# A change to a kernel

A Trainium2 kernel in raw Bass. Each change is traced through the code before it is run; then its result is given, and at the end why.

## The inputs

From the reference program:

~~~python
D_MODEL = 1024
BATCH = 1
SEQ = 256
DEPTH = 1
MIX_WIDTH = D_MODEL
N_MLSTM_HEADS = 4
MLSTM_HEAD_DIM = 128
MLSTM_WIDTH = N_MLSTM_HEADS * MLSTM_HEAD_DIM
N_SB_HEADS = 8
SB_HEAD_DIM = 64
SB_WIDTH = N_SB_HEADS * SB_HEAD_DIM
CONV_WIDTH = 4
MLSTM_CHUNK = 128
SB_BLOCK = 128
PROJ_WIDTH = 4 * MLSTM_WIDTH + 2 * N_MLSTM_HEADS + 3 * SB_WIDTH
PROJ_SPLITS = (2 * MLSTM_WIDTH, 3 * MLSTM_WIDTH, 4 * MLSTM_WIDTH,
               4 * MLSTM_WIDTH + N_MLSTM_HEADS, 4 * MLSTM_WIDTH + 2 * N_MLSTM_HEADS)
MEM_TOKENS = 256
N_XATTN_HEADS = 4
XATTN_HEAD_DIM = D_MODEL // N_XATTN_HEADS
PEER_HEADS = 8
PEER_N_KEYS = 128
PEER_N_EXPERTS = PEER_N_KEYS * PEER_N_KEYS
PEER_TOPK = 16
PEER_QUERY_DIM = 256
PEER_HALF = PEER_QUERY_DIM // 2
PEER_CHUNK = 128
EPS = 1e-6
DEPTH_2 = 2
N_META = 16
D_CONV = 512
CONV_A_WIDTH = 3
DN_HEADS = 4
DN_HEAD_DIM = 128
DN_DIM = DN_HEADS * DN_HEAD_DIM
DN_CONV_WIDTH = 4
DN_CHUNK = 64
D_MIX = D_CONV + DN_DIM
SWA_HEADS = 16
SWA_KV_HEADS = 4
def setup_inputs(seed=0):
    out = dict(first_inputs(seed))
    for name, value in second_inputs(seed + 1).items():
        if name != "x":
            out[name + "_2"] = value
    return out
def setup_inputs(seed=0):
    import zlib
    import numpy as np
    out = dict(_drawn_inputs(seed))
    spreads = {}
    factors = {'conv_b': 2.932,
     'igate_b': 64.0,
     'mlstm_norm_g': 3.519,
     'sb_norm_g': 3.438,
     'xattn_norm_g': 8.0,
     'mem_norm_g': 8.0,
     'ffn_norm_g': 7.608,
     'dn_norm_w_2': 3.315,
     'swa_q_norm_w_2': 8.0,
     'swa_k_norm_w_2': 8.0,
     'swa_sinks_2': 8.0}
    for name, (base, spread) in spreads.items():
        noise = np.random.default_rng([zlib.crc32(name.encode()), seed]).standard_normal(out[name].shape)
        drawn = base * np.exp(spread * noise) if base else spread * noise
        out[name] = __import__('jax').numpy.asarray(drawn.astype(out[name].dtype))
    for name, factor in factors.items():
        out[name] = (out[name] * factor).astype(out[name].dtype)
    return out
~~~

## The kernel

This version passes the check below. Parts that the changes do not touch are left out, as marked.

~~~python
from contextlib import ExitStack
import numpy as np
import concourse.bass as bass
from concourse import mybir
F32 = mybir.dt.float32
F32R = mybir.dt.float32r
U32 = mybir.dt.uint32
BF16 = mybir.dt.bfloat16
ALU = mybir.AluOpType
ACT = mybir.ActivationFunctionType
AX = mybir.AxisListType
P = 128
T1 = 256
T2 = 272
D = 1024
NC = 8
# ... lines 17 to 28 left out
CON = [("ident", 128), ("o1024", 128), ("eps", 1), ("o128", 128), ("bd64", 128), ("ltri", 128), ("ones", 128),
# ... lines 30 to 32 left out
    at, out = 0, {}
# ... lines 34 to 39 left out
STREAM = [("w_in", 14, 8, 256), ("wkv", 8, 8, 256), ("w_out", 4, 8, 256),
          ("wq", 4, 8, 256), ("wo", 4, 8, 256), ("pq", 8, 8, 256),
# ... lines 42 to 52 left out
N_PQ = PLACE[("pq", 0)]
# ... lines 54 to 57 left out
class Dry:
# ... lines 59 to 61 left out
    scalar_tensor_tensor = tensor_tensor_scan = reciprocal = reduce_max = reduce_sum = step
# ... lines 63 to 71 left out
    def up(self, *key):
        assert self.marks.get(key, (self.sem,))[0] is self.sem
        self.n += 1
        self.marks[key] = (self.sem, self.n)
        self.ends[self.name] = (self.sem, self.n)
        return self.sem, 1
    def at(self, *key):
        return self.marks[key] if self.final else self.marks.get(key, (self.sem, 0))
    def now(self):
        return self.sem, self.n
    def end(self, name):
        return self.ends.get(name, (self.sem, 0)) if self.final else (self.sem, 0)
    def wait_ge(self, sem, value):
        if value and self.passed.get(sem.name, 0) < value:
            self.passed[sem.name] = value
            self.e.wait_ge(sem, value)
# ... lines 88 to 107 left out
def build(nc, d):
    top = ExitStack()
    with top:
        def sbuf(ctx, name, shape, dt=F32):
            return ctx.enter_context(nc.sbuf_tensor(name, shape, dt))
        def sem(name):
            return top.enter_context(nc.semaphore(name))
        T = Lane({s: sem(f"tensor_{s}") for s in STAGES})
        V = Lane({s: sem(f"vector_{s}") for s in STAGES})
        A = Lane({s: sem(f"scalar_{s}") for s in STAGES})
        G = Lane({s: sem(f"gpsimd_{s}") for s in STAGES})
        S = Lane({})
# ... lines 120 to 126 left out
        rsb = sbuf(top, "rsb", [P, T2])
# ... lines 128 to 136 left out
        sc = sbuf(zero, "sc", [P, 2, 16, P])
        memT, qk = (sc[:, i, :, :].rearrange("p (c x) b -> p c (x b)", x=2) for i in range(2))
# ... lines 139 to 166 left out
        with ExitStack() as ph:
            qpb = [sbuf(ph, f"qp{i}", [P, 2, T1]) for i in range(2)]
# ... lines 169 to 184 left out
            sm = sbuf(ph, "sm", [P, 2])
# ... lines 186 to 247 left out
        eps = C("eps")
# ... lines 249 to 261 left out
        def act(out, in_, func, bias=0.0, scale=1.0, accum=None):
            if accum is None:
                return A.e.activation(out, in_, func, bias=bias, scale=scale)
            return A.e.activation(out, in_, func, bias=bias, scale=scale, accum_out=accum)
# ... lines 266 to 318 left out
        PJ = ([("w_in", i, j) for i in MIXED for j in range(2)] + [("wkv", i, j) for i in range(8) for j in range(2)]
              + [(name, i, j) for name in ("w_out", "wq", "wo", "pq") for i in range(8 if name == "pq" else 4) for j in range(2)])
# ... lines 321 to 329 left out
        def pbank(name, i, j):
            return B[PBANK[name, i, j][0]]
        def proj(name, i, j, rhs, width, ready):
# ... lines 333 to 336 left out
            project(name, i, j, pbank(name, i, j)[:, 0:width], rhs, width, ready)
# ... lines 338 to 347 left out
        def proj_tok(name, i, j, lhs, block, last, ready):
# ... lines 349 to 351 left out
            w, o, was = weights(n), pbank(name, i, j)[0:ln, 0:f], PBANK[name, i, j][1]
# ... lines 353 to 364 left out
        def root_scalar(key, width, bank, rs=rsb):
            A.wait_ge(*T.at(key, "sum"))
            act(rs[:, 0:width], bank[:, 0:width], ACT.Sqrt, bias=eps).then_inc(*A.up(key, "root"))
# ... lines 368 to 372 left out
        def norm_of_vector(key, width, rs=rsb):
            V.wait_ge(*A.at(key, "root"))
            V.e.reciprocal(rs[:, 0:width], rs[:, 0:width]).then_inc(*V.up(key, "rs"))
            V.wait_ge(*V.now())
# ... lines 377 to 387 left out
        def sum_tensor(key, width, bank, sq=sqT):
            T.wait_ge(*G.at(key, "acc"))
            mm(bank[:, 0:width], [(C("o1024"), sq[:, 0, 0:width])]).then_inc(*T.up(key, "sum"))
        def columns_tensor(key, blocks, bank, rs=rsb):
            T.wait_ge(*V.at(key, "rs"))
            for n, (s, ln) in enumerate(blocks):
                ins = mm(bank[0:ln, 300 + n:301 + n], [(rs[0:1, s:s + ln], C("ones")[0:1, 0:1])])
            ins.then_inc(*T.up(key, "col"))
        def scaled_vector(to, bank, key, width, rs=rsb, np_=P):
            V.wait_ge(*V.at(key, "rs"))
            return V.e.tensor_tensor(to, bank, rs[0:np_, 0:width], ALU.mult)
# ... lines 399 to 529 left out
        def mlstm_vector(h, s):
# ... lines 531 to 550 left out
            elif s == 10:
                V.wait_ge(*V.at("m1", h))
                V.e.reciprocal(e0, e0).then_inc(*V.up("m2", h))
# ... lines 554 to 560 left out
            elif s == 16:
                V.wait_ge(*A.at("lroot", h))
                V.e.reciprocal(ea[:, 0:T1], ea[:, 0:T1]).then_inc(*V.up("rroot", h))
                V.wait_ge(*V.now())
                stt(mixed[:, h, :], e0, vcol("ml_g", h), ea[:, 0:T1], ALU.mult, ALU.mult).then_inc(*V.up("mix", h))
        def mlstm_scalar(h, s):
# ... lines 567 to 575 left out
            elif s == 15:
                A.wait_ge(*T.at("lR", h))
                act(ea[:, 0:T1], b1[:, 0:T1], ACT.Sqrt, bias=eps).then_inc(*A.up("lroot", h))
        def stick_tensor(h, s):
            a, z, b, p, lo, hi = stick_bufs(h)
            if s == 0:
                T.wait_ge(*V.at("ev", "w_in", 8 + p // 2, p % 2))
                T.wait_ge(*V.at("ev", "w_in", 10 + p // 2, p % 2))
                if h < 4:
                    T.wait_ge(*(A.at("lroot", 1 + h // 2) if h % 2 else V.at("num", 1 + h // 2)))
                    if h == 2:
                        T.wait_ge(*A.at("nm", "root"))
# ... lines 588 to 608 left out
        def stick_vector(h, s):
# ... lines 610 to 630 left out
            elif s == 15 and h % 2:
                V.wait_ge(*A.at("sroot", h))
                V.e.reciprocal(z[:, 0:T1], z[:, 0:T1]).then_inc(*V.up("sroot", h))
                V.wait_ge(*V.now())
                stt(mixed[:, 4 + p, :], qs[:, p, :], vcol("sb_g", p), z[:, 0:T1], ALU.mult, ALU.mult).then_inc(*V.up("mix", 4 + p))
        def stick_scalar(h, s):
# ... lines 637 to 653 left out
            elif s == 14 and h % 2:
                A.wait_ge(*T.at("sR", h))
                act(z[:, 0:T1], b[:, 0:T1], ACT.Sqrt, bias=eps).then_inc(*A.up("sroot", h))
        def add_x_vector(name, i, j, width):
# ... lines 658 to 660 left out
            V.e.tensor_tensor(x, pbank(name, i, j)[:, 0:width], x, ALU.add).then_inc(*V.up("ev", name, i, j))
        def pre1_vector(c):
# ... lines 663 to 667 left out
            scaled_vector(pre[:, k, 3:3 + T1], pbank("w_in", i, j)[:, 0:T1], "n1", T1).then_inc(*V.up("ev", "w_in", i, j))
# ... lines 669 to 690 left out
        def values1_scalar(i):
            A.wait_ge(*V.at("n1", "col"))
            for j in range(2):
                A.wait_ge(*T.at("pj", "w_in", i, j))
                act(vtok[:, j, (i - 4) * 256:(i - 4) * 256 + 256], pbank("w_in", i, j)[:, 0:256], ACT.Copy,
# ... lines 696 to 699 left out
        def outs1_vector(i):
            for j in range(2):
                V.wait_ge(*T.at("pj", "w_in", i, j))
                scaled_vector(og[:, 2 * (i - 6) + j, :], pbank("w_in", i, j)[:, 0:T1], "n1", T1).then_inc(*V.up("ev", "w_in", i, j))
        def mix1_vector():
# ... lines 705 to 716 left out
            norm_of_vector("n1", T1)
# ... lines 718 to 727 left out
            V.e.tensor_tensor(li, b[0:4, 0:T1], rsb[0:4, 0:T1], ALU.mult).then_inc(*V.up("gate_raw", 0))
            V.e.tensor_tensor(tmp, b[0:4, T1:2 * T1], rsb[0:4, 0:T1], ALU.mult).then_inc(*V.up("gate_raw", 1))
# ... lines 730 to 763 left out
            for x in MIX:
# ... lines 765 to 776 left out
                if x[0] == "nm":
                    if x[1] == 1:
                        norm_of_vector("nm", T1, rsm)
# ... lines 780 to 785 left out
                if name == "w_in" and i < 12:
                    V.wait_ge(*T.at("pj", name, i, j))
                    to = (qs if i < 10 else ks)[:, 2 * (i % 2) + j, :]
                    scaled_vector(to, pbank(name, i, j)[:, 0:T1], "n1", T1).then_inc(*V.up("ev", name, i, j))
                elif name == "wkv" and i < 4:
                    V.wait_ge(*T.at("pj", name, i, j))
                    scaled_vector(kTm[:, 2 * i + j, :], pbank(name, i, j)[:, 0:T1], "nm", T1, rsm).then_inc(*V.up("ev", name, i, j))
# ... lines 793 to 801 left out
        def mix1_scalar():
# ... lines 803 to 845 left out
            for x in MIX:
# ... lines 847 to 869 left out
                if name == "w_in" and i > 11:
                    A.wait_ge(*T.at("pj", name, i, j))
                    act(vs[:, j, (i - 12) * 256:(i - 12) * 256 + 256], pbank(name, i, j)[:, 0:256], ACT.Copy,
                        scale=rcol[:, j:j + 1]).then_inc(*A.up("ev", name, i, j))
                elif name == "wkv" and i > 3:
                    A.wait_ge(*V.at("nm", "col"))
                    A.wait_ge(*T.at("pj", name, i, j))
                    act(vtm[:, j, (i - 4) * 256:(i - 4) * 256 + 256], pbank(name, i, j)[:, 0:256], ACT.Copy,
# ... lines 878 to 916 left out
        def xat_head_tensor(h, s):
            b, b2 = x_banks(h)
            if s in (0, 6):
                n = s // 6
                for i in range(2):
                    T.wait_ge(*V.at("ev", "wq", h, i))
                if s == 0 and h == 0:
                    T.wait_ge(*A.at("nx", "root"))
                if s == 6:
                    T.wait_ge(*A.at("xe", h, 0))
                mm(b[:, 0:T1], [(qT[:, 2 * h + i, n * P:n * P + P], kTm[:, 2 * h + i, :]) for i in range(2)]).then_inc(*T.up("xS", h, n))
            elif s == 13:
                T.wait_ge(*A.at("xe", h, 1))
                T.wait_ge(*V.at("xp", h, 1))
                for n in range(2):
                    for mt in range(2):
                        ins = tr(b[:, mt * T1 + n * P:mt * T1 + n * P + P], eb[2 * h + n][:, mt * P:mt * P + P], P)
                ins.then_inc(*T.up("xT", h))
            elif s in (14, 15):
                i = s - 14
                T.wait_ge(*V.at("xt", h))
                if i == 1 and h > 1:
                    T.wait_ge(*V.at("ev", "wq", 3, h - 2))
                c = 2 * h + i
                o = (b2 if i else b)[:, 0:T1]
                mm(o, [(vtm[:, mt, c * P:c * P + P], pT[h][:, mt, :]) for mt in range(2)]).then_inc(*T.up("xO", c))
        def xat_head_vector(h, s):
            b, b2 = x_banks(h)
            n, k = divmod(s, 6)
            q = xst[:, 2 * h + n, :] if n < 2 else None
            if n < 2 and k == 1:
                V.wait_ge(*T.at("xS", h, n))
                V.e.reduce_max(q[:, 0:1], b[:, 0:T1], AX.X).then_inc(*V.up("xm", h, n))
            elif n < 2 and k == 2:
                V.wait_ge(*V.at("xm", h, n))
                ts(q[:, 1:2], q[:, 0:1], -1.0 / 16.0, ALU.mult).then_inc(*V.up("xn", h, n))
            elif n < 2 and k == 4:
                V.wait_ge(*A.at("xe", h, n))
                V.e.reciprocal(q[:, 3:4], q[:, 2:3]).then_inc(*V.up("xr", h, n))
            elif n < 2 and k == 5:
                V.wait_ge(*V.at("xr", h, n))
                e = eb[2 * h + n]
                ts(e[:, :], e[:, :], q[:, 3:4], ALU.mult).then_inc(*V.up("xp", h, n))
            elif s == 13:
                V.wait_ge(*T.at("xT", h))
                V.e.tensor_copy(pT[h][:, :, :].rearrange("p a t -> p (a t)"), b[:, :]).then_inc(*V.up("xt", h))
        def xat_head_scalar(h, s):
            b, b2 = x_banks(h)
            n, k = divmod(s, 6)
            if n < 2 and k == 3:
                q = xst[:, 2 * h + n, :]
                A.wait_ge(*V.at("xn", h, n))
                act(eb[2 * h + n][:, :], b[:, 0:T1], ACT.Exp, bias=q[:, 1:2], scale=1.0 / 16.0, accum=q[:, 2:3]).then_inc(*A.up("xe", h, n))
            elif s in (15, 16):
                c = 2 * h + s - 15
                A.wait_ge(*T.at("xO", c))
                copyA(oT[:, c, :], (b2 if s == 16 else b)[:, 0:T1]).then_inc(*A.up("xo", c))
        def x_added(q, c):
            q.wait_ge(*V.at("ev", "w_out", c // 2, c % 2))
        def stage_wait(q, name):
            for other in (T, V, A, G):
                q.wait_ge(*other.end(name))
        def xat_vector():
            V.stage("xat")
            gain_vector("nx", XR, "xat_g", T1, H1, NC - 2)
            gain_vector("nx", XR, "xat_g", T1, H1, NC - 1)
            stage_wait(V, "mix1")
            for i in range(4):
                ahead(PLACE["wq", i], split_vector)
                if i == 0:
                    norm_of_vector("nx", T1)
                for j in range(2):
                    V.wait_ge(*T.at("pj", "wq", i, j))
                    scaled_vector(qT[:, 2 * i + j, :], pbank("wq", i, j)[:, 0:T1], "nx", T1).then_inc(*V.up("ev", "wq", i, j))
            for h, s in XAT:
                xat_head_vector(h, s)
            for c in range(NC):
                V.wait_ge(*A.at("ohi", c))
                V.e.tensor_tensor(H1[1][:, c, :], oT[:, c, :], H1[0][:, c, :].bitcast(F32), ALU.subtract).then_inc(*V.up("olo", c))
            for i in range(4):
                ahead(PLACE["wo", i], split_vector)
                for j in range(2):
                    add_x_vector("wo", i, j, T1)
                if i:
                    residual2_vector(2 * i - 2)
# ... lines 1002 to 1009 stand in the diff
            gain_scalar("np", XR, "ffn_g", T1, HP[0], c)
            square_scalar("np", XR, T1, c, HSQ)
        def xat_scalar():
            A.stage("xat")
            residual_scalar(NC - 2)
            residual_scalar(NC - 1)
            stage_wait(A, "mix1")
            A.e.dma_start(sub[:, :, :], d["subT"][:, :, :]).then_inc(s_sub, 16)
            for i in range(4):
                ahead(PLACE["wq", i], split_scalar)
                if i == 0:
                    root_scalar("nx", T1, B[2])
            for h, s in XAT:
                xat_head_scalar(h, s)
            A.wait_ge(*T.at("pj", "wq", 3, 1))
            for c in range(NC):
                A.wait_ge(*A.at("xo", c))
                copyA(H1[0][:, c, :], oT[:, c, :]).then_inc(*A.up("ohi", c))
            for i in range(4):
                ahead(PLACE["wo", i], split_scalar)
                if i:
                    residual2_scalar(2 * i - 2)
                    residual2_scalar(2 * i - 1)
            residual2_scalar(NC - 2)
            residual2_scalar(NC - 1)
        def xat_gpsimd():
            G.stage("xat")
            squares_gpsimd("nx", T1)
            squares_gpsimd("np", T1, HSQ)
        HSQ = memT
        EARLY = 2 * P - 50
        SQE = ytok[:, 0:8 * 144].rearrange("p (c t) -> p c t", c=NC)
        SQL = ytok[:, 1088:1088 + D].rearrange("p (c t) -> p c t", c=NC)
        def gf2(c):
            return sub[:, c, :]
        def scores_of(h):
            return [("scores", h, s) for s in range(3)]
        def choice_of(n, h):
            return [("choose", n, h, s) for s in range(19)]
        def peer_plan():
            first, second = scores_of(0), choice_of(0, 0)
            out = first + second[:7] + [("tokens",)] + second[7:11] + [("gexp", 0, 0)] + second[11:] + scores_of(1)
            todo = []
            for h in range(1, 7):
                steps = choice_of(0, h)
                todo += [("parts", h + 1)] + steps[:6] + scores_of(h + 1) + steps[6:]
            todo += choice_of(0, 7)
            for h in range(8):
                todo += choice_of(1, h)
            taken, late = {("choose", 0, 0, 18)}, []
            def pump(steps, q):
                for x in todo[:steps]:
                    if x[0] == "choose" and x[3] == 18 and late:
                        out.append(late.pop()[1])
                    out.append(x)
                    taken.add(x)
                    if x[0] == "choose" and x[3] == 10:
                        late.append((q, ("gexp",) + x[1:3]))
                del todo[:steps]
            for q in range(2 * P + LAG):
                if q < 2 * P:
                    n, e_ = divmod(q, P)
                    while ("choose", n, e_ // 16, 18) not in taken:
                        pump(1, q)
                    out.append(("u", q))
                    pump(3 if q < 16 else 2, q)
                    if q >= EARLY and (q - EARLY) % 3 == 0 and q < EARLY + 30:
                        assert not todo
                        out.append(("early", (q - EARLY) // 3))
                if q >= LAG:
                    out.append(("v", q - LAG))
                    if late and late[0][0] <= q - LAG:
                        out.append(late.pop()[1])
            return out
        PEER = peer_plan()
        def cand_jobs(n, h):
            return [(sv_[:, q, :], si[:, q, :], sc[:, n, 2 * h + q, :], s2[:, q, 0:P]) for q in range(2)]
        def final_jobs():
            return [(best[:, :], pos[:, :], cand[:, :], s2[:, 0, :])]
        def before_choice(n, h):
            return (n, h - 1) if h else (n - 1, 7)
        def choose_vector(n, h, s):
            key = ("ch", n, h)
            pv, pi = pf[:, :, :], pij[:, :, :]
            if s in (0, 6):
                if s == 0:
                    V.wait_ge(*A.at("sc", n, h))
                else:
                    V.wait_ge(*V.at(*key, "cand"))
                for q, (v, _, src, _) in enumerate(cand_jobs(n, h) if s == 0 else final_jobs()):
                    V.e.max(v[:, 0:8], src).then_inc(*V.up(*key, s, q))
            elif s in (1, 7):
                for q, (v, _, src, scr) in enumerate(cand_jobs(n, h) if s == 1 else final_jobs()):
                    V.wait_ge(*V.at(*key, s - 1, q))
                    V.e.match_replace(scr, v[:, 0:8], src, LOWEST).then_inc(*V.up(*key, s, q))
            elif s in (2, 8):
                for q, (v, ids, src, _) in enumerate(cand_jobs(n, h) if s == 2 else final_jobs()):
                    V.e.max_index(ids[:, 0:8], v[:, 0:8], src).then_inc(*V.up(*key, s, q))
            elif s in (3, 9):
                for q, (v, _, _, scr) in enumerate(cand_jobs(n, h) if s == 3 else final_jobs()):
                    V.wait_ge(*V.at(*key, s - 2, q))
                    V.e.max(v[:, 8:16], scr).then_inc(*V.up(*key, s, q))
            elif s in (4, 10):
                for q, (v, ids, _, scr) in enumerate(cand_jobs(n, h) if s == 4 else final_jobs()):
                    V.wait_ge(*V.at(*key, s - 1, q))
                    V.e.max_index(ids[:, 8:16], v[:, 8:16], scr).then_inc(*V.up(*key, s, q))
                V.wait_ge(*V.now())
                if s == 4:
                    V.e.tensor_copy(sif[:, :, :], si[:, :, :]).then_inc(*V.up(*key, "sif"))
                else:
                    V.e.tensor_tensor(gat[:, n, h, :], best[:, :], best[:, 0:1].to_broadcast([P, 16]), ALU.subtract).then_inc(*V.up(*key, "gap"))
            elif s == 5:
                V.wait_ge(*V.at(*key, 4, 1))
                a = sv_[:, 0, :].unsqueeze(2).to_broadcast([P, 16, 16])
                b_ = sv_[:, 1, :].unsqueeze(1).to_broadcast([P, 16, 16])
                V.e.tensor_tensor(cand[:, :].rearrange("p (i j) -> p i j", i=16), a, b_, ALU.add).then_inc(*V.up(*key, "cand"))
            elif s == 11:
                V.wait_ge(*V.at(*key, 10, 0))
                V.e.tensor_single_scalar(pij[:, 0, :], pos[:, :], 4, ALU.logical_shift_right).then_inc(*V.up(*key, "i"))
                V.e.tensor_single_scalar(pij[:, 1, :], pos[:, :], 15, ALU.bitwise_and).then_inc(*V.up(*key, "j"))
                V.wait_ge(*V.now())
                V.e.tensor_copy(pv, pi).then_inc(*V.up(*key, "pf"))
            elif s < 18:
                side, k = divmod(s - 12, 3)
                o3 = oneh[:, :].rearrange("p (k i) -> p k i", k=16)
                if k == 0:
                    V.wait_ge(*V.at(*key, "eid", 0) if side else V.at(*key, "pf"))
                    V.e.tensor_tensor(o3, C("iota").unsqueeze(1).to_broadcast([P, 16, 16]),
                                      pf[:, side, :].unsqueeze(2).to_broadcast([P, 16, 16]), ALU.is_equal).then_inc(*V.up(*key, "hit", side))
                elif k == 1:
                    V.wait_ge(*V.at(*key, "hit", side))
                    V.e.tensor_tensor(o3, o3, sif[:, side, :].unsqueeze(1).to_broadcast([P, 16, 16]), ALU.mult).then_inc(*V.up(*key, "pick", side))
                else:
                    V.wait_ge(*V.at(*key, "pick", side))
                    V.e.reduce_sum(eid[:, side, :], o3, AX.X).then_inc(*V.up(*key, "eid", side))
            else:
                g = gat[:, n, h, :]
                V.wait_ge(*V.at(*key, "eid", 1))
                stt(eid[:, 0, :], eid[:, 0, :], 128.0, eid[:, 1, :], ALU.mult, ALU.add).then_inc(*V.up(*key, "expert"))
                V.wait_ge(*V.now())
                V.e.tensor_copy(idx[:, n, 16 * h:16 * h + 16], eid[:, 0, :]).then_inc(*V.up("idx", n, h))
                V.wait_ge(*A.at("gexp", n, h))
                V.e.reciprocal(sm[:, 1:2], sm[:, 0:1]).then_inc(*V.up(*key, "rsum"))
                V.wait_ge(*V.now())
                ts(g, g, sm[:, 1:2], ALU.mult).then_inc(*V.up("gat", n, h))
        def peer_vector():
            V.stage("peer")
            at, n = VCOL["an0"]
# ... lines 1158 to 1169 stand in the diff
                        scaled_vector(qpb[h % 2][:, j, :], pbank("pq", h, j)[:, 0:T1], "np", T1).then_inc(*V.up("ev", "pq", h, j))
                elif x[0] == "parts":
                    ahead(N_PQ + x[1], split_vector)
                elif x[0] == "tokens":
                    columns_vector("np", TB, B[2], 0)
                elif x[0] == "choose":
                    choose_vector(*x[1:])
                elif x[0] == "u":
                    q = x[1]
                    n, e_ = divmod(q, P)
                    V.wait_ge(s_uv[q % NU], 16 * (q // NU + 1))
                    V.wait_ge(*A.at("htok", n, 1))
                    u_ = uv[q % NU][:, 0:D]
                    V.e.tensor_tensor_reduce(u_, u_, htok[:, n, :], 1.0, 0.0, ALU.mult, ALU.add, acts[:, n, e_:e_ + 1]).then_inc(*V.up("dot", q))
                elif x[0] == "early":
                    early_vector(x[1])
                elif x[0] == "v" and x[1] % P == P - 1:
                    added_vector(x[1] // P)
        def added_vector(n):
            for half in range(2):
                hs = slice(half * 512, half * 512 + 512)
                V.wait_ge(*T.at("y", n * P + P - 1, half))
                V.wait_ge(*(T.at("early") if n else T.at("htok", 1, 1)))
                V.e.tensor_copy(ytok[:, hs], B[4 + 2 * n + half][:, :]).then_inc(*V.up("ytok", n, half))
            for half in range(2):
                V.wait_ge(*T.at("yT", n, half))
                xs = XR[:, 4 * half:4 * half + 4, n * P:n * P + P]
                V.e.tensor_tensor(xs, B[half][:, :].rearrange("p (c t) -> p c t", c=4), xs, ALU.add).then_inc(*V.up("peer_x", n, half))
        def early_vector(k):
            at = VCOL["an0"][0]
            if k == 0:
                for c in range(NC):
                    ts(gf2(c), C("o1024"), vcol("fin_g", c), ALU.mult, s2=vcol("fin_g", c), op1=ALU.mult).then_inc(*V.up("gf2", 0, c))
                for c in range(NC):
                    V.wait_ge(*V.at("gf2", 0, c))
                    stt(gf2(c), C("o1024"), EPS, gf2(c), ALU.mult, ALU.add).then_inc(*V.up("gf2", 1, c))
            elif k in (1, 7):
                split_vector(N_L2 + k // 7)
            elif 1 < k < 6:
                for c in (2 * k - 4, 2 * k - 3):
                    V.wait_ge(*A.at("early", "hi", c))
                    stt(HH[1][:, c, 16:144], XR[:, c, 0:P], gfa[:, c:c + 1], HH[0][:, c, 16:144].bitcast(F32),
                        ALU.mult, ALU.subtract).then_inc(*V.up("early", "lo", c))
                    V.wait_ge(*A.at("early", "meta", c))
                    stt(HH[1][:, c, 0:16], xT[:, c, 0:16], vec[:, at + c:at + c + 1], HH[0][:, c, 0:16].bitcast(F32),
                        ALU.mult, ALU.subtract).then_inc(*V.up("early", "metalo", c))
        def early_scalar(k):
            if k in (0, 6):
                split_scalar(N_L2 + k // 6)
            elif 0 < k < 5:
                A.wait_ge(*V.at("gfa"))
                A.wait_ge(s_meta, 16)
                A.wait_ge(*V.at("peer_x", 0, 1))
                A.wait_ge(*V.at("gat", 1, 7))
                for c in (2 * k - 2, 2 * k - 1):
                    act(HH[0][:, c, 16:144], XR[:, c, 0:P], ACT.Copy, scale=gfa[:, c:c + 1]).then_inc(*A.up("early", "hi", c))
                    act(HH[0][:, c, 0:16], xT[:, c, 0:16], ACT.Copy, scale=vcol("an0", c)).then_inc(*A.up("early", "meta", c))
            elif k == 5:
                act(SQE, xT[:, :, 0:144], ACT.Square).then_inc(*A.up("early", "sq"))
        def early_tensor(k):
            if k == 7:
                T.wait_ge(*A.at("early", "sq"))
                mm(B[2][:, 16:144], [(C("o1024"), SQE[:, c, 16:144]) for c in range(NC)])
            elif k == 8:
                T.wait_ge(*V.at("gf2", 1, 7))
                mm(B[3][:, 16:144], [(gf2(c), SQE[:, c, 16:144]) for c in range(NC)])
            elif k == 9:
                mm(B[3][:, 0:16], [(C("o1024"), SQE[:, c, 0:16]) for c in range(NC)]).then_inc(*T.up("early"))
# ... lines 1238 to 1251 stand in the diff
                    A.wait_ge(*V.at("np", "col"))
                    for n in range(2):
                        for half in range(2):
                            A.wait_ge(*T.at("htok", n, half))
                            act(htok[:, n, half * 512:half * 512 + 512], B[4 + 2 * n + half][:, :], ACT.Copy,
                                scale=rcol[:, n:n + 1]).then_inc(*A.up("htok", n, half))
                elif x[0] == "gexp":
                    _, n, h = x
                    g = gat[:, n, h, :]
                    A.wait_ge(*V.at("ch", n, h, "gap"))
                    if n + h:
                        A.wait_ge(*V.at("gat", *before_choice(n, h)))
                    act(g, g, ACT.Exp, accum=sm[:, 0:1]).then_inc(*A.up("gexp", n, h))
                elif x[0] == "early":
                    early_scalar(x[1])
                elif x[0] == "v":
                    q = x[1]
                    n, e_ = divmod(q, P)
                    a_ = acts[:, n, e_:e_ + 1]
                    A.wait_ge(*V.at("dot", q))
                    act(a_, a_, ACT.Gelu).then_inc(*A.up("gelu", q))
                    A.wait_ge(*A.at("gelu", q))
                    A.wait_ge(*V.at("gat", n, e_ // 16))
                    act(a_, a_, ACT.Copy, scale=gat[:, n, e_ // 16, e_ % 16:e_ % 16 + 1]).then_inc(*A.up("act", q))
                    A.wait_ge(*A.at("act", q))
                    if q >= NDG:
                        A.wait_ge(*T.at("y", q - NDG, 1))
                    act(dg[q % NDG][:, :], ident, ACT.Copy, scale=acts[:, n, e_:e_ + 1]).then_inc(*A.up("diag", q))
        def peer_gpsimd():
            stage_wait(G, "xat")
            G.stage("peer")
            for x in PEER:
                if x[0] == "u":
                    q = x[1]
                    n, e_ = divmod(q, P)
                    G.wait_ge(*V.at("idx", n, e_ // 16))
                    if q >= NU:
                        G.wait_ge(*T.at("y", q - NU, 1))
                    G.e.indirect_dma_start(uv[q % NU][:, :], None, d["uv"][:, :],
                                           bass.IndirectOffsetOnAxis(ap=idx[:, n, e_:e_ + 1], axis=0)).then_inc(s_uv[q % NU], 16)
        def peer_tensor():
            T.stage("peer")
            def h_ready(c):
                T.wait_ge(*V.at("np", "lo", c))
            for x in PEER:
                if x[0] == "scores" and x[2] < 2:
                    proj("pq", x[1], x[2], HP, T1, h_ready)
                    if x[1:] == (0, 0):
                        stage_wait(T, "xat")
                        sum_tensor("np", T1, B[2], HSQ)
                elif x[0] == "scores":
# ... lines 1303 to 1309 stand in the diff
                            T.wait_ge(*V.at("np", "col"))
# ... lines 1311 to 1316 stand in the diff
                elif x[0] == "early":
                    early_tensor(x[1])
                elif x[0] == "tokens":
                    T.wait_ge(*V.at("np", "xg"))
                    T.wait_ge(*A.at("sc", 1, 0))
                    columns_tensor("np", TB, B[2])
                    for n in range(2):
                        for half in range(2):
                            for q in range(4):
                                ins = tr(B[4 + 2 * n + half][:, q * P:q * P + P], sqT[:, 4 * half + q, n * P:n * P + P], P)
                            ins.then_inc(*T.up("htok", n, half))
                elif x[0] == "v":
                    q = x[1]
                    n, e_ = divmod(q, P)
                    T.wait_ge(*A.at("diag", q))
                    T.wait_ge(*A.at("htok", 1, 1))
                    T.wait_ge(s_uv[q % NU], 16 * (q // NU + 1))
                    for half in range(2):
                        mm(B[4 + 2 * n + half][:, :], [(dg[q % NDG][:, :], uv[q % NU][:, D + half * 512:D + half * 512 + 512])],
                           e_ == 0, e_ == P - 1).then_inc(*T.up("y", q, half))
                    if e_ == P - 1:
                        for half in range(2):
                            T.wait_ge(*V.at("ytok", n, half))
                            if n:
                                T.wait_ge(*V.at("peer_x", 0, half))
                            else:
                                T.wait_ge(*V.at("ev", "pq", 7, half))
                            for r in range(4):
                                c = 4 * half + r
                                ins = tr(B[half][:, r * P:r * P + P], ytok[:, c * P:c * P + P], P)
                            ins.then_inc(*T.up("yT", n, half))
        def fin_vector():
            V.stage("fin")
            for c in range(NC):
                V.wait_ge(*A.at("an0", "hi", c))
                stt(HH[1][:, c, 144:T2], XR[:, c, P:T1], gfa[:, c:c + 1], HH[0][:, c, 144:T2].bitcast(F32),
                    ALU.mult, ALU.subtract).then_inc(*V.up("an0", "lo", c))
            stage_wait(V, "peer")
            split_vector(N_L2 + 2)
            norm_of_vector("an0", T2)
        def fin_scalar():
            A.stage("fin")
            for half in range(2):
                A.wait_ge(*V.at("peer_x", 1, half))
                for c in range(4 * half, 4 * half + 4):
                    act(HH[0][:, c, 144:T2], XR[:, c, P:T1], ACT.Copy, scale=gfa[:, c:c + 1]).then_inc(*A.up("an0", "hi", c))
                if half == 0:
                    A.wait_ge(*T.at("yT", 1, 1))
                act(SQL[:, 4 * half:4 * half + 4, :], XR[:, 4 * half:4 * half + 4, P:T1], ACT.Square).then_inc(*A.up("an0", "sq", half))
            stage_wait(A, "peer")
            split_scalar(N_L2 + 2)
            A.wait_ge(*T.at("an0", "sum"))
            act(rsb[:, 16:T2], B[3][:, 16:T2], ACT.Sqrt, bias=gfa[:, 8:9]).then_inc(*A.up("an0", "root_x"))
            act(rsb[:, 0:16], B[3][:, 0:16], ACT.Sqrt, bias=eps).then_inc(*A.up("an0", "root"))
            act(rsf, B[2][:, 16:T2], ACT.Sqrt, bias=eps).then_inc(*A.up("nf", "root"))
        def fin_tensor():
            T.stage("fin")
        NL = [[i for i, q in enumerate(LEVELS) if q < ln] for _, ln in CHUNKS]
        CSTEPS = [9 + 4 * (len(x) - 1) for x in NL]
        def delta_rounds():
            out = rounds([("unit", 0), ("unit", 1)], 9, 2, 1)
            out = [[x + (s,) for x, s in r] for r in out]
            out += [[("bd", 0, 0)]] + [[("bd", h - 1, 1), ("bd", h, 0)] for h in range(1, 4)] + [[("bd", 3, 1)]]
            out += [[("be", 0, 0)]] + [[("be", h - 1, 1), ("be", h, 0)] for h in range(1, 4)] + [[("be", 3, 1), ("kbe", 0, 0)]]
            live, todo = [], [1, 2, 0]
            while live or todo:
                if todo:
                    live.append([todo.pop(0), 0])
                out.append([("chunk", ci, s) for ci, s in live])
                for x in live:
                    x[1] += 1
                live = [x for x in live if x[1] < CSTEPS[x[0]]]
            out.append([("qe", 0, 0)])
            for ci in range(3):
                for s in range(0 if ci else 1, 5):
                    out.append([("rec", ci, s)])
            return out + [[("out", 0, s)] for s in range(9)]
        def mixer2_plan():
            turns = delta_rounds()
            side = [[] for _ in turns]
# ... lines 1397 to 1421 left out
        def heads(bank, ln, n=None):
# ... lines 1423 to 1434 left out
        def mix2_tensor():
# ... lines 1436 to 1449 left out
            for x in MIX2:
# ... lines 1451 to 1456 left out
                elif x[0] == "dcols":
                    T.wait_ge(*V.at("decay", 2))
                    T.wait_ge(*A.at("nf", "root"))
# ... lines 1460 to 1471 left out
        def out2_tensor(i, j):
            n, o, was = PLACE["w_out2", i], pbank("w_out2", i, j)[:, 0:T2], PBANK["w_out2", i, j][1]
# ... lines 1474 to 1483 left out
        def out2_vector(i, j):
            c = 4 * (i % 2) + j
            V.wait_ge(*T.at("pj", "w_out2", i, j))
            V.e.tensor_tensor(xT[:, c, :], pbank("w_out2", i, j)[:, 0:T2], xT[:, c, :], ALU.add).then_inc(*V.up("ev", "w_out2", i, j))
# ... lines 1488 to 1494 left out
        def delta_tensor(what, h, s):
            if what == "unit":
                q, sq = h, (bbt, kbe)[h]
                bs, bb = B[2 + 3 * q], (B[3 + 3 * q], B[4 + 3 * q])
                if s == 1:
                    T.wait_ge(*A.at("nf", "root"))
# ... lines 1501 to 1531 left out
        def delta_vector(what, h, s):
            if what == "unit":
                q, base = h, (0, 4)[h]
                if s == 3:
                    V.wait_ge(*A.at("uroot", q))
                    V.e.reciprocal(nrm[:, q, :], nrm[:, q, :]).then_inc(*V.up("urs", q))
# ... lines 1538 to 1550 left out
            elif what == "out" and s == 3:
                V.wait_ge(*A.at("oroot"))
                V.e.reciprocal(nrm[:, 0, :], nrm[:, 0, :]).then_inc(*V.up("ors"))
# ... lines 1554 to 1561 left out
        def delta_scalar(what, h, s):
            if what == "unit":
# ... lines 1564 to 1566 left out
                elif s == 2:
                    A.wait_ge(*T.at("usum", q))
                    act(nrm[:, q, :], B[2 + 3 * q][0:4, 0:T2], ACT.Sqrt, bias=eps[0:4, :]).then_inc(*A.up("uroot", q))
# ... lines 1570 to 1578 left out
            elif what == "out" and s == 2:
                A.wait_ge(*T.at("osum"))
                act(nrm[:, 0, :], B[7][0:4, 0:T2], ACT.Sqrt, bias=eps[0:4, :], scale=1.0 / 128).then_inc(*A.up("oroot"))
# ... lines 1582 to 1586 left out
            def at(b, h):
                return b[0:ln, h * ln:h * ln + ln]
# ... lines 1589 to 1769 left out
        def pre2_vector(i, j):
# ... lines 1771 to 1775 left out
            scaled_vector(pre2[:, k, 3:3 + T2], pbank("w_in2", i, j)[:, 0:T2], "an0", T2).then_inc(*V.up("ev", "w_in2", i, j))
# ... lines 1777 to 1792 left out
        def side2_vector(i, j):
            b = pbank("w_in2", i, j)[:, 0:T2]
# ... lines 1795 to 1805 left out
            else:
# ... lines 1807 to 1809 left out
                if part == 0:
                    scaled_vector(cva[:, k, :], b, "an0", T2).then_inc(*V.up("ev", "w_in2", i, j))
                    V.wait_ge(*V.now())
                    V.e.tensor_tensor(cva[:, k, :], cva[:, k, :], rsb[:, :], ALU.mult).then_inc(*V.up("gate_in", c))
                elif part == 1:
                    V.wait_ge(*V.at("gate_in", c))
                    V.e.tensor_tensor(ain[:, k, 2:2 + T2], b, cva[:, k, :], ALU.mult).then_inc(*V.up("ev", "w_in2", i, j))
# ... lines 1817 to 1820 left out
                    V.e.tensor_tensor(cva[:, k, :], cva[:, k, :], rsb[:, :], ALU.mult).then_inc(*V.up("cas", c))
# ... lines 1822 to 1824 left out
                    V.e.tensor_tensor(sqT[:, c, :], b, cva[:, k, :], ALU.mult).then_inc(*V.up("ev", "w_in2", i, j))
# ... lines 1826 to 1924 left out
        def final_norm_vector(c):
            if c == 0:
                V.wait_ge(*A.at("nf", "root"))
                V.e.reciprocal(rsf, rsf).then_inc(*V.up("nf", "rs"))
# ... lines 1929 to 2003 left out
        def ffn_tensor(l):
# ... lines 2005 to 2012 left out
            for c in range(22):
                for j in range(2):
# ... lines 2015 to 2017 left out
                    elif c == 2 and j == 1:
                        T.wait_ge(*A.at(norm, "root"))
# ... lines 2020 to 2039 left out
        def ffn_vector(l):
# ... lines 2041 to 2057 left out
            for c in range(22):
                s = c % 3
                if c == 0:
                    ahead(PLACE[f"up{l}", 0], split_vector)
                    norm_of_vector(norm, T2)
# ... lines 2063 to 2065 left out
                V.e.tensor_tensor(gp[:, s, 2:2 + gw], ffn_bank(c, 0)[:, 0:gw], rsb[:, lo:T2], ALU.mult).then_inc(*V.up("gpre", l, c))
# ... lines 2067 to 2080 left out
            for c, half in DOWN:
                ahead(PLACE[f"dn{l}", 2 * c + half], split_vector)
                if half:
                    V.wait_ge(*T.at("pj", f"dn{l}", 2 * c + 1))
                    y = ga[:, c % 3, 0:nt]
                    V.e.tensor_tensor(y, B[2 + (c + 2) % 6][:, 0:nt], rsb[:, at:T2], ALU.mult).then_inc(*V.up("down", l, c))
                    V.wait_ge(*V.now())
                    V.e.tensor_tensor(xT[:, c, at:T2], y, xT[:, c, at:T2], ALU.add).then_inc(*V.up("ev", f"dn{l}", c))
# ... lines 2089 to 2130 left out
        KN = [("kn", "flush", 0), ("kn", "root", 0), ("kn", "rcp", 0), ("kn", "bc", 0)] + [("kn", "scl", c) for c in range(4)]
# ... lines 2132 to 2185 left out
        def k_sum_tensor(c):
            T.wait_ge(*A.at("sq2", "k", c))
            if c == 0:
                T.wait_ge(*A.at("an1", "root"))
            mm(B[2][0:4, 0:T2], [(C("selc", 4 * c, 4 * c + 4), tw[c % 3][:, :])], c == 0, c == 3).then_inc(*T.up("rsum2", "k", c))
        def so_tensor(i, j):
            n, o, was = PLACE["so", i], pbank("so", i, j)[:, 0:T2], PBANK["so", i, j][1]
# ... lines 2193 to 2239 left out
        def idle_tensor(name, i, j):
# ... lines 2241 to 2243 left out
            for _ in range(3):
                T.e.matmul(pbank(name, i, j)[:, :], idle[:, 0:P], idle[:, P:640], start=True, stop=True, skip_group_check=True)
        def query_tensor(i, k):
            j, part = divmod(k, 3)
            n, o, was = PLACE["sq", i], pbank("sq", i, j)[:, 0:T2], PBANK["sq", i, j][1]
# ... lines 2249 to 2275 left out
        def queries_vector(i, s):
            if s == 2:
                V.wait_ge(*A.at("rroot2", "q", i))
                V.e.reciprocal(nq[:, i % 2, :], nq[:, i % 2, :]).then_inc(*V.up("rrow", "q", i))
# ... lines 2280 to 2283 left out
        def queries_scalar(i, s):
# ... lines 2285 to 2289 left out
            elif s == 2:
# ... lines 2291 to 2293 left out
                act(nq[:, i % 2, :], B[4][0:4, 0:T2], ACT.Sqrt, bias=eps[0:4, :], scale=1.0 / 64).then_inc(*A.up("rroot2", "q", i))
# ... lines 2295 to 2328 left out
        def pair_vector(k, s):
# ... lines 2330 to 2349 left out
            elif s == 5:
# ... lines 2351 to 2353 left out
                V.e.reciprocal(q[6], q[5]).then_inc(*V.up("srcp", k))
# ... lines 2355 to 2418 left out
        def meta_vector(it, s):
# ... lines 2420 to 2442 left out
            elif s == 6:
                V.wait_ge(*V.at("ssum", it))
                V.e.reciprocal(q[5], q[4]).then_inc(*V.up("srcp", it))
# ... lines 2446 to 2473 left out
        def so_vector(i, j):
# ... lines 2475 to 2478 left out
            V.e.tensor_tensor(xT[:, c, :], pbank("so", i, j)[:, 0:T2], xT[:, c, :], ALU.add).then_inc(*V.up("ev", "so", i, j))
# ... lines 2480 to 2482 left out
        def swa_vector():
# ... lines 2484 to 2486 left out
            norm_of_vector("an1", T2)
            for x in SWA:
                if x[0] == "pj" and x[1] == "so":
                    so_vector(x[2], x[3])
                elif x[0] == "sq":
# ... lines 2492 to 2494 left out
                    elif part == 2:
                        V.wait_ge(*T.at("pj", "sq", x[1], j))
                        scaled_vector(qT2[:, 2 * x[1] + j, :], pbank("sq", x[1], j)[:, 0:T2], "an1", T2).then_inc(*V.up("ev", "sq", x[1], j))
                elif x[0] == "pj":
# ... lines 2499 to 2501 left out
                    if name != "sv":
                        V.wait_ge(*T.at("pj", name, i, j))
                        scaled_vector(kT2[:, 2 * i + j, :], pbank(name, i, j)[:, 0:T2], "an1", T2).then_inc(*V.up("ev", name, i, j))
                    if x[1:] == ("sk", 1, 1):
                        columns_vector("an1", CHUNKS, B[4], 0)
                elif x[0] == "kn" and x[1] == "rcp":
                    V.wait_ge(*A.at("rroot2", "k"))
                    V.e.reciprocal(nk_[:, :], nk_[:, :]).then_inc(*V.up("rrow", "k"))
# ... lines 2510 to 2529 left out
        def swa_scalar():
# ... lines 2531 to 2533 left out
            for x in SWA:
# ... lines 2535 to 2540 left out
                if x[0] == "pj" and x[1] == "sv":
# ... lines 2542 to 2545 left out
                    act(vt2[0:ln, n, i * 256:i * 256 + 256], pbank("sv", i, n)[0:ln, 0:256], ACT.Copy,
# ... lines 2547 to 2553 left out
                elif x[0] == "kn" and x[1] == "root":
                    A.wait_ge(*T.at("rsum2", "k", 3))
                    act(nk_[:, :], B[2][0:4, 0:T2], ACT.Sqrt, bias=eps[0:4, :], scale=1.0 / 128).then_inc(*A.up("rroot2", "k"))
# ... lines 2557 to 2641 left out
def constants():
    c = np.zeros((P, NCON), np.float32)
    def put(name, a):
        at, n = CCOL[name]
# ... lines 2646 to 2673 left out
    put("eps", np.full((P, 1), EPS))
# ... lines 2675 to 2685 left out
def kernel(**inputs):
# ... lines 2687 to 2697 left out
        at, n = VCOL[name]
# ... lines 2699 to 2728 left out
        return np.repeat(x.reshape(D, 4, 1, 64), 2, axis=2).reshape(D, 512)
# ... lines 2730 to 2737 left out
    src = {"w_in": np.concatenate([w[:, :2048], w[:, 2056:]], 1), "wkv": a["xattn_wkv"][0], "w_out": a["w_out"][0],
           "wq": a["xattn_wq"][0], "wo": a["xattn_wo"][0], "pq": a["peer_wq"][0],
# ... lines 2740 to 2754 left out
~~~

## The check

Each version is built for the chip and then run in the instruction-level simulator with its race detector on. The run must end, and the outputs must be finite and agree with the reference within bounds. A version can fail by a data race, a semaphore race, a deadlock, NaN or inf, wrong values, a read of memory that it has not written, or a refusal by the build. The simulator fills memory that was never written with NaN and refuses most reads of bytes that still belong to an earlier tile.

## Change 1, to the kernel above

~~~diff
--- before.py
+++ after.py
@@ -1002,8 +1002,13 @@
                     residual2_vector(2 * i - 1)
             residual2_vector(NC - 2)
             residual2_vector(NC - 1)
+            for c in range(4, NC):
+                token_part_vector(c)
         def residual2_vector(c):
             gain_vector("np", XR, "ffn_g", T1, HP, c)
+            if c < 4:
+                token_part_vector(c)
+        def token_part_vector(c):
             ts(sqT[:, c, 0:T1], XR[:, c, :], vcol("ffn_g", c), ALU.mult).then_inc(*V.up("np", "xg"))
         def residual2_scalar(c):
             A.wait_ge(*V.at("ev", "wo", c // 2, c % 2))
@@ -1158,12 +1163,21 @@
             fg = VCOL["fin_g"][0]
             V.e.tensor_tensor(gfa[:, 0:8], vec[:, at:at + n], vec[:, fg:fg + n], ALU.mult).then_inc(*V.up("gfa"))
             ts(gfa[:, 8:9], eps, EPS, ALU.mult).then_inc(*V.up("eps2"))
-            norm_of_vector("np", T1)
+            V.wait_ge(*A.at("np", "root"))
+            V.e.reciprocal(rsb[:, 0:P], rsb[:, 0:P]).then_inc(*V.up("np", "rs0"))
             stage_wait(V, "xat")
+            V.wait_ge(*V.at("np", "rs0"))
+            for j in range(2):
+                V.wait_ge(*T.at("pj", "pq", 0, j))
+                V.e.tensor_tensor(qpb[0][:, j, 0:P], pbank("pq", 0, j)[:, 0:P], rsb[:, 0:P], ALU.mult).then_inc(*V.up("q0", j))
+            V.e.reciprocal(rsb[:, P:T1], rsb[:, P:T1]).then_inc(*V.up("np", "rs"))
+            V.wait_ge(*V.now())
+            for j in range(2):
+                V.e.tensor_tensor(qpb[0][:, j, P:T1], pbank("pq", 0, j)[:, P:T1], rsb[:, P:T1], ALU.mult).then_inc(*V.up("ev", "pq", 0, j))
             for x in PEER:
                 if x[0] == "scores":
                     h, j = x[1], x[2]
-                    if j < 2:
+                    if j < 2 and h:
                         V.wait_ge(*T.at("pj", "pq", h, j))
                         if h > 1:
                             V.wait_ge(*T.at("sc", h - 2))
@@ -1238,14 +1252,17 @@
         def peer_scalar():
             stage_wait(A, "xat")
             A.stage("peer")
+            act(sm[:, 1:2], eps, ACT.Sqrt).then_inc(*A.up("junk"))
             root_scalar("np", T1, B[2])
             for x in PEER:
                 if x[0] == "parts":
                     ahead(N_PQ + x[1], split_scalar)
                 elif x[0] == "scores" and x[2] == 2:
                     h = x[1]
-                    A.wait_ge(*T.at("sc", h))
+                    A.wait_ge(*(T.at("sc", h) if h else T.at("sc0")))
                     for n in range(2):
+                        if n and h == 0:
+                            A.wait_ge(*T.at("sc", 0))
                         copyA(sc[:, n, 2 * h:2 * h + 2, :].rearrange("p a b -> p (a b)"),
                               B[2 + h % 2][:, n * 256:n * 256 + 256]).then_inc(*A.up("sc", n, h))
                 elif x[0] == "tokens":
@@ -1303,7 +1320,7 @@
                     h = x[1]
                     b = B[2 + h % 2]
                     T.wait_ge(s_sub, 16)
-                    T.wait_ge(*V.at("ev", "pq", h, 1))
+                    T.wait_ge(*(V.at("ev", "pq", h, 1) if h else V.at("q0", 1)))
                     if h > 1:
                         T.wait_ge(*A.at("sc", 1, h - 2))
                         if h == 2:
@@ -1311,6 +1328,10 @@
                     elif h == 0:
                         T.wait_ge(*A.at("np", "root"))
                     for n in range(2):
+                        if n and h == 0:
+                            ins.then_inc(*T.up("sc0"))
+                            T.wait_ge(*V.at("ev", "pq", 0, 1))
+                            T.wait_ge(*A.at("sc", 0, 0))
                         for j in range(2):
                             ins = mm(b[:, (2 * n + j) * P:(2 * n + j + 1) * P], [(qpb[h % 2][:, j, n * P:n * P + P], sub[:, 2 * h + j, :])])
                     ins.then_inc(*T.up("sc", h))
~~~

### Trace

1. The diff, in order.
 - Hunk 1: the write of `sqT[:, c, 0:T1]` (mark `("np","xg")`) moves into `token_part_vector`. It runs at once for c below 4, and after the last `residual2_vector` for c = 4..7.
 - Hunk 2: the single reciprocal of `rsb[:, 0:T1]` becomes two halves, marked `rs0` and `rs`. The head-0 query scaling into `qpb[0]` moves ahead of the PEER loop in two token halves, marked `("q0", j)` and `("ev","pq",0,j)`. The loop skips h = 0.
 - Hunk 3: ScalarE writes `sm[:, 1:2]` with a Sqrt of `eps` (mark `junk`). For h = 0 it waits `sc0` before copying n = 0, and `("sc",0)` before n = 1.
 - Hunk 4: TensorE's head-0 score step waits `("q0",1)`. Between n = 0 and n = 1 it raises `sc0`, then waits `("ev","pq",0,1)` and `A.at("sc",0,0)`. The bank is B[2].

2. Hunk 1, coverage. The wo loop calls `residual2_vector` with 0,1 at i = 1, then 2,3, then 4,5; the two trailing calls are 6,7. Token parts 0..3 run inline and 4..7 in the new loop, so each c is written once. Both names are closures resolved at call time, so definition order is harmless.

3. Hunk 1, readers. Can TensorE transpose `sqT` before columns 4..7 exist? The tokens step has `T.wait_ge(*V.at("np", "xg"))`. `up` overwrites the mark each time and `at` returns the final mark, which is c = 7, the last write. The VectorE queue is FIFO, so that count covers the earlier ones. The np sum reads `HSQ`, not `sqT`, so the older norm's use of `sqT` only gains distance. `XR[:, c, :]` was added by VectorE itself (`add_x_vector`); deferral places c = 4..7 after the gain and residual calls for those columns. The body of `gain_vector` is left out, but the moved reads come no earlier than before relative to it. The move closes.

4. Hunk 1, liveness. `stage_wait(T, "xat")` now includes the late token parts in `V.end("xat")`. Those instructions carry no wait of their own, so no cycle forms.

5. Hunk 2, `rsb` ordering. ScalarE writes `rsb[:, 0:256]` and raises `root`; VectorE waits `A.at("np", "root")`, then inverts columns 0..127 in place. The Trainium skill warns that VectorE's drain does not make a same-engine read after write safe. The code waits `V.at("np","rs0")` before the first multiply that reads 0..127. The second reciprocal touches 128..255 only, and `V.wait_ge(*V.now())` stands before its readers. Both read-after-writes are fenced.

6. Hunk 2, other readers of `rsb`. `columns_tensor("np", ...)` waits `V.at("np","rs")` and reads row 0 over all tokens. `rs` is raised by the second reciprocal, after `rs0` on the same in-order lane, so both halves are done. Later `scaled_vector` calls wait the same mark. Each key is raised in one stage only, so `up`'s assertion holds: `xg` belongs to xat, while `rs0`, `rs`, `q0` and `ev` for pq all belong to peer.

7. Hunk 2, PSUM. For j = 0 and 1, `V.wait_ge(*T.at("pj", "pq", 0, j))` precedes the first read of each bank. The second-half reads follow on the same queue. Could TensorE refill a pq bank between the halves? The `("ev","pq",0,j)` mark is raised only by the second-half multiply of that j, so a reuse gated on it comes after both reads. The gate inside `proj` is left out, but it receives the same key with a later meaning. Each multiply has one PSUM input and one SBUF input, within the rule of at most one PSUM tensor input.

8. Hunk 2, phase memory. Is `qpb[0]` written while its bytes serve an earlier phase? `stage_wait(V, "xat")` still stands ahead of the first `qpb` write; only `gfa` and `rsb` are written before it. For h = 0 the loop has nothing left to do, as `j < 2 and h` is false. Head 2, the next user of `qpb[0]`, waits `T.at("sc", 0)`, raised after the n = 1 matmuls, so it covers both halves.

9. Hunk 3, the junk write. `sm` is `[P, 2]` in a phase stack. The Sqrt follows `stage_wait(A, "xat")`, which waits the ends of TensorE, VectorE, ScalarE and GpSimd, so those engines' xat compute instructions are finished. Input and output are both `[P, 1]` float32 in SBUF, legal for ScalarE. VectorE later writes the same column with `reciprocal(sm[:, 1:2], sm[:, 0:1])`, after `A.at("gexp", n, h)`. ScalarE is strict FIFO and its lane's count includes `junk`, so that wait orders the two writes. No one reads the junk value: the `ts` that reads column 1 waits for the reciprocal first.

10. Hunk 3, the copy for n = 0. Target `sc[:, 0, 0:2, :]` lies in `memT`, which is also `HSQ`. TensorE read `HSQ` for the np sum; ScalarE passed `T.at(key, "sum")` in `root_scalar` before any score copy. The overwrite is safe. The target for n = 1 is the other plane, written later than n = 0, as before.

11. Hunk 4, first half. TensorE waits `("q0",1)`, raised after both j multiplies over tokens 0..127. The n = 0 matmuls read `qpb[0][:, j, 0:128]` and write B[2] columns 0..127 and 128..255. VectorE may meanwhile write `qpb[0][:, j, 128:256]`: separate byte ranges for each j, so no overlap. `A.at("np","root")` keeps the writes off the bank until the sum was read.

12. Hunk 4, the split. `ins` at the n = 1 entry is the n = 0, j = 1 matmul, with no earlier increment on it, and it gets `sc0`. The Trainium skill states that matmuls complete in program order, so `sc0` covers j = 0 too. ScalarE then reads columns 0..255. Does TensorE hit that same bank during the read? The skill's PSUM page makes different columns of one bank collide, so this matters. `T.wait_ge(*A.at("sc", 0, 0))` holds n = 1 until that copy completed. The n = 1 matmuls fill 256..511, and ScalarE waits `("sc",0)` before copying them.

13. Hunk 4, accumulation and second operands. A later opening matmul clears written bits over the bank, not data; columns 0..255 are finished and already copied, so nothing is lost. The n = 1 operands wait `V.at("ev","pq",0,1)`, raised last of the second-half multiplies, covering j = 0 by queue order.

14. Cycle check. VectorE's prologue needs `root`, the stage ends and `pj` 0,0 and 0,1. TensorE supplies sum and both projections before the score step. TensorE's n = 1 needs ScalarE's first copy, which needs only `sc0`; ScalarE's second copy needs `sc`. VectorE's first choice needs `("sc",0,0)` and comes after its prologue. No wait points backwards.

15. Later users of B[2]. The tokens step waits `A.at("sc", 1, 0)`, and head 2 waits `A.at("sc", 1, 0)`; both mean the second half was copied. Key `("sc0",)` collides with no other.

16. Weighing. No fault was found. The riskiest access is TensorE's n = 1 write into B[2] beside ScalarE's read of the first half; it is closed by `T.wait_ge(*A.at("sc", 0, 0))`. What remains is the left-out text, chiefly the bank gates and the phase layout around `sm`. The arithmetic is the same in value, so the forecast is that the version passes.

Verdict before the run: it passes the check (chance of passing: 90 in 100).

### Result

The version passed the check.

## Why change 1 passed

A near version failed with a data race:

~~~text
PsumBankConflict: PSUM bank conflict (core 0): PE WRITE(bank2) and the earlier Activation READ(bank2) both use PSUM bank 2, partitions 0-31, and nothing orders them: the earlier instruction is Activation instruction #238 and engine PE is only synchronized with Activation instructions through #237.
Prior Instruction I-4489 : ACT Activation wait:S[tensor_peer]>=4 out=[dt.float32@sc_set:[[4096, 128], [1, 256]]] in=[dt.float32@bank2_set:[[512, 128], [1, 256]], 0, 1, 0] func=ActivationFunctionType.Copy  update:S[scalar_peer]++1
[cut]
~~~

From that version to this one:

~~~diff
--- before.py
+++ after.py
@@ -1332,4 +1332,5 @@
                             ins.then_inc(*T.up("sc0"))
                             T.wait_ge(*V.at("ev", "pq", 0, 1))
+                            T.wait_ge(*A.at("sc", 0, 0))
                         for j in range(2):
                             ins = mm(b[:, (2 * n + j) * P:(2 * n + j + 1) * P], [(qpb[h % 2][:, j, n * P:n * P + P], sub[:, 2 * h + j, :])])
~~~

The fragile place is the split of head 0's scores in B[2]. TensorE writes token block n = 0 into columns 0..255 and raises `sc0`. ScalarE waits `sc0` and copies `B[2 + h % 2][:, n * 256:n * 256 + 256]`, while TensorE goes on to n = 1, columns 256..511 of the same bank. Disjoint columns do not help: the PSUM skill page states that two engines on the same bank and quadrant collide even at disjoint columns. `T.wait_ge(*V.at("ev", "pq", 0, 1))` gives no order against ScalarE's copy, since VectorE's second-half scaling does not wait for it.

The line that keeps it right is `T.wait_ge(*A.at("sc", 0, 0))`, before the n = 1 matmuls. The near version differs by that line alone. Its message names a PE write and an Activation read, both on bank 2, with the read a Copy of 256 columns waiting on `S[tensor_peer]>=4` and writing `sc_set`; that fits the n = 0 copy. PE was synchronized with Activation only through #237, one short of that copy, #238.

The other direction is closed by `A.wait_ge(*T.at("sc", 0))` before the n = 1 copy. No cycle arises, because the first copy needs only `sc0`.

On a chip. No chip run of this version is shown, and a pass in the simulator leaves that open.

The trace in hindsight. The forecast was right. Step 12 decided it: it asked whether TensorE hits the bank during ScalarE's read, took the disjoint-columns rule from the PSUM page, and named the wait that closes it; the near version's message confirms that exact pair. Steps 3 and 7 leaned on code that is left out (in `gain_vector` and `proj`), and step 16 admitted the bank gates and the phase layout around `sm`; the pass settles those for the simulator's run only.

To carry over. When a step that fills one PSUM bank is split so that another engine reads the first part early, check that the writer waits for that read to complete before writing the rest of the bank in the same quadrant, even at other columns.
